# A change to a kernel

A Trainium2 kernel in Tile. Each change is traced through the code before it is run; then its result is given, and at the end why.

## The inputs

From the reference program:

~~~python
D_MODEL = 1024
BATCH = 1
SEQ = 512
DEPTH = 2
DEC_BATCH = 1
DEC_SEQ = 512
PAST_LEN = 128
GRID_W = 64
QBLK = 128
N_MEM = 256
EPS = 1e-6
ROPE_THETA = 10000.0
A_HEADS = 8
A_KV_HEADS = 2
A_GROUP = A_HEADS // A_KV_HEADS
A_DIM = 64
B_HEADS = 4
B_DIM = 64
B_VDIM = 2 * B_DIM
A_Q = A_HEADS * A_DIM
A_KV = A_KV_HEADS * A_DIM
B_QK = B_HEADS * 2 * B_DIM
B_V = B_HEADS * B_VDIM
EVEN_IN = A_Q + 2 * A_KV + 2 * B_QK + B_V
EVEN_MIX = A_HEADS * A_DIM + B_HEADS * B_VDIM
C_HEADS = 16
C_Q_RANK = 384
C_KV_RANK = 256
C_NOPE = 64
C_ROPE = 32
C_VDIM = 64
ODD_IN = C_Q_RANK + C_KV_RANK + C_ROPE
C_MIX = C_HEADS * C_VDIM
X_HEADS = 4
X_DIM = D_MODEL // X_HEADS
D_FF = ((-(-8 * D_MODEL // 3) + 255) // 256) * 256
N_EVEN = (DEPTH + 1) // 2
N_ODD = DEPTH // 2
kernel_name = 'hybrid_gqa_diff_mla_encoder'
~~~

The reference program's inputs, by name, type and shape:

~~~text
x_prompt: float32 [1, 512, 1024]
x_sample: float32 [1, 512, 1024]
mem_prompt: float32 [1, 256, 1024]
mem_sample: float32 [1, 256, 1024]
norm_mix: float32 [2, 1024]
e_w_in: float32 [1, 1024, 2304]
e_q_norm: float32 [1, 64]
e_k_norm: float32 [1, 64]
e_lam_q1: float32 [1, 64]
e_lam_k1: float32 [1, 64]
e_lam_q2: float32 [1, 64]
e_lam_k2: float32 [1, 64]
e_subln: float32 [1, 128]
e_w_out: float32 [1, 1024, 1024]
o_w_in: float32 [1, 1024, 672]
o_q_norm: float32 [1, 384]
o_kv_norm: float32 [1, 256]
o_w_uq: float32 [1, 384, 1536]
o_w_ukv: float32 [1, 256, 2048]
o_w_out: float32 [1, 1024, 1024]
norm_cross: float32 [2, 1024]
norm_mem: float32 [2, 1024]
w_cq: float32 [2, 1024, 1024]
w_ckv: float32 [2, 1024, 2048]
w_co: float32 [2, 1024, 1024]
norm_ffn: float32 [2, 1024]
w_gu: float32 [2, 1024, 5632]
w_down: float32 [2, 2816, 1024]
final_norm: float32 [1024]
~~~

## The kernel

This version passes the check below. Parts that the changes do not touch are left out, as marked.

~~~python
import math
from itertools import chain
from contextlib import ExitStack
import concourse.bass as bass
import concourse.tile as tile
from concourse import mybir
from concourse._compat import with_exitstack
F32 = mybir.dt.float32
F32R = mybir.dt.float32r
F16 = mybir.dt.float16
I32 = mybir.dt.int32
AF = mybir.ActivationFunctionType
ALU = mybir.AluOpType
AX = mybir.AxisListType
MUL, ADD, SUB = ALU.mult, ALU.add, ALU.subtract
D = 1024
T = 512
KC = 8
NMEM = 256
NFF = 22
EPS = 1e-6
LAM_INIT = 0.8 - 0.6 * math.exp(-0.3 * 0)
MLA_SCALE = 96.0 ** -0.5
SLOPES = [2.0 ** (-2 * (h + 1)) for h in range(4)]
G_MIX, G_CROSS, G_MEM, G_FFN, G_FIN, G_OQ, G_OKV, G_SUB, G_AE, G_AO, G_AK = (
    0, 16, 32, 48, 64, 72, 75, 77, 78, 79, 80)
N_G = 81
@with_exitstack
def trunk_kernel(ctx, tc, xt, memt, gains, lams, w_in0, w_out0, w_in1, w_uq, w_ukv, w_out1,
# ... lines 30 to 32 left out
    PSUM = bass.MemoryType.PSUM
    pool = lambda name, bufs, **k: ctx.enter_context(tc.tile_pool(name=name, bufs=bufs, **k))
# ... lines 35 to 48 left out
    def nm(s):
        uid[0] += 1
        return f"{s}{uid[0]}"
    def u_tile(grp, k, dt=F32R):
        return u2.tile([128, T], dt, tag=f"u{grp}{k // 4}", name=nm("u"))
    def f_tile():
        return f_p.tile([128, T], F32, tag="f", name=nm("f"))
    def psum(p, tag):
        return p.tile([128, T], F32, tag=tag, name=nm(tag))
    pg = lambda: psum(ps_g, "pg")
    pss = lambda: psum(ps_s, "pss")
    pt_ = lambda: psum(ps_t, "pt")
    pa = lambda: psum(ps_a, "pa")
    def raw(ap):
        return ap.bitcast(F32)
    def dram(shape):
        return dr.tile(shape, F32, tag=nm("d"), name=nm("dram"))
    dma = nc.sync.dma_start
    ident = cn.tile([128, 128], F32, name="ident")
    gn = cn.tile([128, N_G], F32, name="gn")
    nc.scalar.dma_start(gn, gains)
    blk = cn.tile([128, 8], F32, name="blk")
    cols = cn.tile([128, 8], F32, name="cols")
# ... lines 72 to 74 left out
    def split(hi, lo, f, eng=None):
        nc.scalar.copy(hi, f)
        (eng or nc.vector).tensor_tensor(out=lo, in0=f, in1=raw(hi), op=SUB)
    def load_w(src, n=1024, first=False):
        r = wr_p.tile([128, 1024], F32, tag="wr", name=nm("wr"))
        h = wh_p.tile([128, 1024], F32R, tag="wh", name=nm("wh"))
        l = wl_p.tile([128, 1024], F32R, tag="wl", name=nm("wl"))
        step = 256 if first else n
        for c in range(0, n, step):
            cs = slice(c, c + step)
            dma(r[:, cs], src[:, cs])
            nc.scalar.copy(h[:, cs], r[:, cs])
            (nc.vector if first else nc.gpsimd).tensor_tensor(out=l[:, cs], in0=r[:, cs],
                                                              in1=raw(h[:, cs]), op=SUB)
        return lambda i, n=1: (h[:, i * 128:(i + n) * 128], l[:, i * 128:(i + n) * 128])
    def gemm(ps, ws, xs):
        n = len(ws)
        for i, ((wh, wl), (xh, xl)) in enumerate(zip(ws, xs)):
            nc.tensor.matmul(ps, lhsT=wh, rhs=xh, start=(i == 0), stop=False)
            nc.tensor.matmul(ps, lhsT=wh, rhs=xl, start=False, stop=False)
            nc.tensor.matmul(ps, lhsT=wl, rhs=xh, start=False, stop=(i == n - 1))
    def newton(ps, n, inv, who=""):
        v = sm.tile([128, 4 if who else 32], F32, tag="v" + who, name=nm("v"), bufs=1)[:, :n]
        y = sm.tile([128, 4 if who else 32], F32, tag="y" + who, name=nm("y"), bufs=1)[:, :n]
        z = sm.tile([128, 4 if who else 32], F32, tag="z" + who, name=nm("z"), bufs=1)[:, :n]
# ... lines 100 to 110 left out
    def rstd(*args, **kw):
        return rstd_begin(*args, **kw)()
    def rstd_begin(ssq, dim, tmp=None, px=pa, who="", fac=None, inv=None, cols=None):
# ... lines 114 to 127 left out
        def end():
            p2 = px()
            for t in range(4):
                ts = slice(t * 128, (t + 1) * 128)
                nc.tensor.transpose(p2[:, ts], e[:, ts], ident)
            r = r_p.tile([128, T], F32, tag="r" + who, name=nm("r"), bufs=1 if who else 4)
            nc.scalar.copy(r, p2)
            return r
        return end
    def rstd_both(ssqs, dim, e):
# ... lines 138 to 147 left out
        for b in range(2):
# ... lines 149 to 152 left out
            r = r_p.tile([128, T], F32, tag="r", name=nm("r"), bufs=4)
# ... lines 154 to 175 left out
    class Stats:
        def __init__(self):
            self.t = None
        def add(self, f, eng=None, sq=None):
            first = self.t is None
            if first:
                self.t = r_p.tile([128, T], F32, tag="ssq", name=nm("ssq"), bufs=2)
            q = self.t if first else f_tile()
            if sq:
                sq.tensor_tensor(out=q, in0=f, in1=f, op=MUL)
            else:
                nc.scalar.activation(q, f, AF.Square)
            if not first:
                self.last = (eng or nc.gpsimd).tensor_tensor(out=self.t, in0=self.t, in1=q, op=ADD)
    def gsplit(f, g, grp, k):
        hi, lo = u_tile(grp, k), u_tile(grp, k)
        nc.scalar.activation(hi, f, AF.Copy, scale=gn[:, g:g + 1])
        nc.vector.scalar_tensor_tensor(out=lo, in0=f, scalar=gn[:, g:g + 1], in1=raw(hi), op0=MUL,
                                       op1=SUB)
        return hi, lo
    def run(gen):
        for _ in gen:
            pass
    def woven(main, fill, ratio):
        due = 0.0
        for c in main:
            yield c
            due += c * ratio
            while due > 0:
                got = next(fill, None)
                if got is None:
                    break
                yield got
                due -= got
    def weave(main, fill, ratio):
        run(woven(main, fill, ratio))
    def until(fill, done):
        while not done():
            next(fill)
    res = [[xt[m][:, b * T:(b + 1) * T] for m in range(KC)] for b in range(2)]
    xs = [[None] * KC, [None] * KC]
    R = [None, None]
    def load_x(at, g, ws):
        st = [Stats(), Stats()]
        for m in range(KC):
            if m == 1:
                ws.append(load_w(w_in0[1], first=True))
            for b in range(2):
                f = u_tile("B", m, F32)
                dma(f, res[b][m])
                if (b, m) == (0, 0):
                    ws.append(load_w(w_in0[0], first=True))
                if (b, m) == (1, 2):
                    dma(ident, ident_d)
                    dma(blk, blk_d)
                xs[b][m] = gsplit(f, g + m, "AC"[b], m)
                st[b].add(f, nc.vector if b else None, nc.gpsimd if b else None)
        R[:] = rstd_both([x.t for x in st], D,
                         at.tile([128, 2 * T], F32, tag="pt", name=nm("e"), bufs=4))
    def spill(b, m, f):
        d = dram([128, T])
        dma(d, f)
        res[b][m] = d
    def new_x(b, m, f, g, st, grp):
        spill(b, m, f)
        st.add(f)
        xs[b][m] = gsplit(f, g + m, grp, m)
    def proj_residual(b, wsrc, os_, put, ms=range(KC)):
        st = Stats()
        for m in ms:
            w = load_w(wsrc[m])
            rt = f_p.tile([128, T], F32, tag="res", name=nm("res"), bufs=1)
            dma(rt, res[b][m])
            p = pg()
            gemm(p, [w(k) for k in range(KC)], os_)
            f = f_tile()
            nc.vector.tensor_tensor(out=f, in0=p, in1=rt, op=ADD)
            put(m, f, st)
            yield 5.2
        R[b] = st
    def next_x(b, g, grp):
        return lambda m, f, st: new_x(b, m, f, g, st, grp)
    rms = [None, None]
    def settle(b, px, fac=None, begin=False):
        if isinstance(R[b], Stats):
            inv = None
            if fac is None:
                inv = rms[b] = sm.tile([128, 4], F32, tag="rms", name=nm("rms"), bufs=2)
            R[b] = rstd_begin(R[b].t, D, px=px, fac=fac, inv=inv)
        if callable(R[b]) and not begin:
            R[b] = R[b]()
    kd = [[None] * KC, [None] * KC]
    vd = [[[None] * 2 for _ in range(4)] for _ in range(2)]
    Rm = [None]
    def mem_norm():
        st = Stats()
        for m in range(KC):
            f = f_tile()
            dma(f, memt[m])
            st.add(f)
            yield
        Rm[0] = rstd_begin(st.t, D, px=pg, cols=mr)
        yield
        Rm[0] = Rm[0]()
# ... lines 280 to 324 left out
    def token_major(hi, lo, f):
        p = pg()
        for t in range(4):
            nc.tensor.transpose(p[:, t * 128:(t + 1) * 128], f[:, t * 128:(t + 1) * 128], ident)
        nc.scalar.copy(hi, p)
        nc.vector.tensor_tensor(out=lo, in0=p, in1=raw(hi), op=SUB)
    def token_major_pair(v0, v1, f, p):
        for t in range(4):
            nc.tensor.transpose(p[:, t * 128:(t + 1) * 128], f[:, t * 128:(t + 1) * 128], ident)
        pv = p.rearrange("p (k v e) -> p k v e", k=4, v=2)
        for v, x in enumerate((v0, v1)):
            xv = x.rearrange("p (k s e) -> p k s e", k=4, s=2)
            nc.scalar.copy(xv[:, :, 0], pv[:, :, v])
            nc.vector.tensor_tensor(out=xv[:, :, 1], in0=pv[:, :, v], in1=raw(xv[:, :, 0]), op=SUB)
    def new_o(of, grp, os_):
        k = len(os_)
        hi, lo = u_tile(grp, k), u_tile(grp, k)
        split(hi, lo, of, nc.gpsimd)
        os_.append((hi, lo))
    def softmax(at, s, n, dist=None, slope=1.0, early=False):
        mn = sm.tile([128, 1], F32, tag="mx", name=nm("mx"))
        su = sm.tile([128, 1], F32, tag="su", name=nm("su"))
        rs = sm.tile([128, 1], F32, tag="rs", name=nm("rs"))
        p = at.tile([128, T], F32, tag="p", name=nm("p"), bufs=3)[:, :n]
# ... lines 349 to 358 left out
    def scale_p(p, rs):
        nc.gpsimd.tensor_scalar(out=p, in0=p, scalar1=rs, scalar2=1.0, op0=MUL, op1=MUL)
    def transpose_p(p, nk, ph, pl):
        t = pt_()
        for k in range(nk):
            nc.tensor.transpose(t[:, k * 128:(k + 1) * 128], p[:, k * 128:(k + 1) * 128], ident)
        tv = t[:, :nk * 128].rearrange("p (k q) -> p k q", k=nk)
        nc.scalar.copy(ph, tv)
        nc.vector.tensor_tensor(out=pl, in0=tv, in1=raw(ph), op=SUB)
    def pt_tiles(at):
        return [at.tile([128, 1024], F32R, tag="pt", name=nm("ptt"), bufs=4) for _ in range(2)]
    def qtile(at):
        return at.tile([128, T], F32R, tag="q", name=nm("q"), bufs=nq[0])
    def ktile(at):
        x = at.tile([128, 2 * T], F32R, tag="kk", name=nm("kk"), bufs=2)
        return x, x[:, :T], x[:, T:]
    nq, nv = [3], [3]
    def vtile(at):
        return at.tile([128, T], F32R, tag="vt", name=nm("vt"), bufs=nv[0])
    def twice(rows, n):
        return rows.unsqueeze(1).broadcast_to([rows.shape[0], 2, n])
    def av64(half, pv, pth, ptl, v):
        o = pv[:, half * 256:(half + 1) * 256]
        for k in range(4):
            vk = v[:, k * 128:(k + 1) * 128]
            nc.tensor.matmul(o, lhsT=vk, rhs=pth[:, k * 256:(k + 1) * 256], start=(k == 0),
                             stop=False)
            nc.tensor.matmul(o, lhsT=vk, rhs=ptl[:, k * 256:(k + 1) * 256], start=False,
                             stop=(k == 3))
    def attend64(at, score, v, of, row, early=False):
        pv = pa()
        for half in range(2):
            pth, ptl = pt_tiles(at)
            for j in range(2):
                t = half * 2 + j
                s = pss()
                score(s, t)
                p, rs = softmax(at, s, T, early=early)
                scale_p(p, rs)
                view = lambda x: x.rearrange("p (k q) -> p k q", k=4)[:, :, j * 128:(j + 1) * 128]
                transpose_p(p, 4, view(pth), view(ptl))
                yield 1.4
            av64(half, pv, pth, ptl, v)
        sh = f_p.tile([128, T], F32, tag="sh", name=nm("sh"), bufs=1)[0:64]
        nc.scalar.copy(sh, pv[64:128])
        nc.vector.tensor_tensor(out=of[row:row + 64], in0=pv[0:64], in1=sh, op=ADD)
    sqA = [[dram([128, 2, 2, T]) for _ in range(2)] for _ in range(2)]
    skA = [dram([64, 2, 2, T]) for _ in range(2)]
    svA = [dram([2, 128, T]) for _ in range(2)]
    sqB = [[dram([128, 2, T]) for _ in range(4)] for _ in range(2)]
    skB = [[dram([128, 2, T]) for _ in range(4)] for _ in range(2)]
    svB = [[dram([2, 128, T]) for _ in range(4)] for _ in range(2)]
    def hl2(at):
        x = at.tile([128, 2 * T], F32R, tag="hl", name=nm("hl"), bufs=2)
        return x, x[:, :T], x[:, T:]
    def tt(eng, out, a, b, op):
        eng.tensor_tensor(out=out, in0=a, in1=b, op=op)
    def in_proj_even(at, first_w):
        cs = at.tile([128, 2 * T], F32, tag="kk", name="ropeA", bufs=2)
        cos, sin = cs[:, :T], cs[:, T:]
        def tmp():
            return at.tile([128, T], F32, tag="p", name=nm("tmp"), bufs=3)
        def hl_():
            return [at.tile([128, T], F32R, tag="vt", name=nm("hl"), bufs=3) for _ in range(2)]
        def tmp2():
            return at.tile([128, T], F32, tag="q", name=nm("tmp"), bufs=nq[0])
        def big():
            return at.tile([128, 1024], F32, tag="pt", name=nm("e"), bufs=4)
        def chunk(m, b, w):
            p = pss() if m == 1 else pg()
            gemm(p, [w(k) for k in range(KC)], xs[b])
            return p
        def rot(a, b_, neg):
            x, y = tmp(), tmp()
            tt(nc.gpsimd, x, a, cos, MUL)
            tt(nc.gpsimd, y, b_, sin, MUL)
            tt(nc.vector, x, x, y, SUB if neg else ADD)
            return x
# ... lines 437 to 476 left out
        for g in range(2):
            eob = []
            for i in range(2):
                w = load_w(w_in0[2 + 2 * g + i])
                e = at.tile([128, 1024], F32, tag="pt", name=nm("eo"), bufs=4)
# ... lines 482 to 494 left out
            for b in range(2):
# ... lines 496 to 499 left out
                for i in range(2):
# ... lines 501 to 505 left out
                    dma(sqA[b][g][:, i, 1], raw(lo))
    def in_proj_diff(at, done):
        def chunk(m, b, w):
            p = pt_() if m == 6 and b else pg()
            gemm(p, [w(k) for k in range(KC)], xs[b])
            return p
# ... lines 512 to 535 left out
    def make_lambda():
        l = f_tile()[:, :256].rearrange("p (i e) -> p i e", i=4)
        dma(l, lams.partition_broadcast(128))
        z = f_tile()[:, :128].rearrange("p (i e) -> p i e", i=2)
        for i in range(2):
            tt(nc.vector, z[:, i], l[:, 2 * i], l[:, 2 * i + 1], MUL)
        s = cn.tile([128, 2], F32, name="lams")
        nc.vector.tensor_reduce(out=s, in_=z, axis=AX.X, op=ADD)
        nc.scalar.activation(s, s, AF.Exp)
        tt(nc.vector, neglam_c, s[:, 1:2], s[:, 0:1], SUB)
        nc.vector.tensor_scalar(out=neglam_c, in0=neglam_c, scalar1=LAM_INIT, scalar2=None, op0=SUB)
        neglam[0] = neglam_c
    nc.vector.tensor_scalar(out=gsub, in0=gn[:, G_SUB:G_SUB + 1], scalar1=1.0 - LAM_INIT,
                            scalar2=None, op0=MUL)
    def attn_gqa(at, b, os_, grp):
        for kv in range(2):
# ... lines 552 to 554 left out
            for pair in range(2):
                of = f_p.tile([128, T], F32, tag="of", name=nm("of"), bufs=1)
# ... lines 557 to 559 left out
                    def score(s, t):
                        lh = q[:, t * 128:(t + 1) * 128]
                        nc.tensor.matmul(s, lhsT=lh, rhs=khh, start=True, stop=False)
                        nc.tensor.matmul(s, lhsT=lh, rhs=kll, start=False, stop=True)
                    yield from attend64(at, score, v, of, 64 * i)
                new_o(of, grp, os_)
    def attn_diff(at, b, tab, h, os_, grp):
        if True:
            vh, vl = vtile(at), vtile(at)
            dma(raw(vh), svB[b][h][0])
            dma(raw(vl), svB[b][h][1])
            st = []
            for c in range(2):
                q, (kk, khh, kll), r0 = qtile(at), ktile(at), 64 * c
                dma(raw(q), sqB[b][h][r0:r0 + 64].rearrange("d s n -> (d s) n"))
                dma(raw(kk), twice(skB[b][h][r0:r0 + 64].rearrange("d s n -> d (s n)"), 2 * T))
                st.append((q, khh, kll))
            pv = pa()
            for half in range(2):
                pth, ptl = pt_tiles(at)
                for j in range(2):
                    t = half * 2 + j
                    pr = []
                    for c in range(2):
                        q, khh, kll = st[c]
                        s = pss()
                        lh = q[:, t * 128:(t + 1) * 128]
                        nc.tensor.matmul(s, lhsT=lh, rhs=khh, start=True, stop=False)
                        nc.tensor.matmul(s, lhsT=lh, rhs=kll, start=False, stop=True)
                        c0 = 384 - 128 * t
                        pr.append(softmax(at, s, T, tab[:, c0:c0 + T], SLOPES[h]))
                    (p0, r0), (p1, r1) = pr
                    scale_p(p0, r0)
                    nc.vector.tensor_scalar(out=r1, in0=r1, scalar1=neglam[0], scalar2=None,
                                            op0=MUL)
                    nc.vector.scalar_tensor_tensor(out=p0, in0=p1, scalar=r1, in1=p0, op0=MUL,
                                                   op1=ADD)
                    view = lambda x: x.rearrange("p (k q) -> p k q", k=4)[:, :, j * 128:
                                                                          (j + 1) * 128]
                    transpose_p(p0, 4, view(pth), view(ptl))
                    yield 2.4
                o = pv[:, half * 256:(half + 1) * 256]
                for k in range(4):
                    gemm_k(o, vh[:, k * 128:(k + 1) * 128], vl[:, k * 128:(k + 1) * 128],
                           pth[:, k * 256:(k + 1) * 256], ptl[:, k * 256:(k + 1) * 256], k == 0,
                           k == 3)
            of = f_p.tile([128, T], F32, tag="of", name=nm("of"), bufs=1)
            nc.scalar.copy(of, pv)
            tmp = lambda: at.tile([128, T], F32, tag="p", name=nm("q"), bufs=3)
            q = tmp()
            nc.scalar.activation(q, of, AF.Square)
            r = rstd(q, 128, tmp, who="a")
            nc.vector.scalar_tensor_tensor(out=of, in0=of, scalar=gsub, in1=r, op0=MUL, op1=MUL)
            new_o(of, grp, os_)
    def gemm_k(o, wh, wl, xh, xl, first, last, **k):
        nc.tensor.matmul(o, lhsT=wh, rhs=xh, start=first, stop=False, **k)
        nc.tensor.matmul(o, lhsT=wh, rhs=xl, start=False, stop=False, **k)
        nc.tensor.matmul(o, lhsT=wl, rhs=xh, start=False, stop=last, **k)
# ... lines 618 to 622 left out
    def mla_in(at):
        cs = at.tile([128, 2 * T], F32, tag="kk", name="ropeK", bufs=2)
# ... lines 625 to 646 left out
        def c_tile(m):
            if m < 3:
                return at.tile([128, 2 * T], F32, tag="pt", name=nm("c"), bufs=4)
            return at.tile([128, T], F32, tag="q", name=nm("c"), bufs=nq[0])
        for lo_m, hi_m, gb, dim in ((0, 3, G_OQ, 384), (3, 5, G_OKV, 256)):
# ... lines 652 to 665 left out
            rs = rstd_both([x.t for x in st], dim,
                           at.tile([128, 2 * T], F32, tag="pt", name=nm("e"), bufs=4))
            for b in range(2):
                r = rs[b]
                for i, f in enumerate(c[b]):
# ... lines 671 to 675 left out
                    hi, lo = u_tile(g_, k_), u_tile(g_, k_)
                    split(hi, lo, f, nc.gpsimd if lo_m and b else None)
                    c_hl[b][lo_m + i] = (hi, lo)
        return c_hl
    def mla_up(at, c_hl, done):
        def qn(w, i, j):
            for b in range(2):
                p = pg()
                gemm(p, [w(i * 3 + k) for k in range(3)], c_hl[b][0:3])
                hl, hi, lo = hl2(at)
                nc.scalar.activation(hi, p, AF.Copy, scale=MLA_SCALE)
                nc.vector.scalar_tensor_tensor(out=lo, in0=p, scalar=MLA_SCALE, in1=raw(hi),
                                               op0=MUL, op1=SUB)
                dma(sqn[b][j], raw(hl))
                yield 1.95
        def keys(w, i, j):
            for b in range(2):
                p = pg()
                gemm(p, [w(i * 2 + k) for k in range(2)], c_hl[b][3:5])
                hl, hi, lo = hl2(at)
                split(hi, lo, p)
                dma(skn[b][j], raw(hl))
                yield 1.4
        def values(w, u):
            wv = [w(4 + 2 * k, 2) for k in range(2)]
            for b in range(2):
                for tp in range(2):
# ... lines 703 to 707 left out
                            gemm_k(p[:, j * 256:(j + 1) * 256], xh, xl, *wv[k], k == 0, k == 1)
                    for j in range(2):
                        t = tp * 2 + j
                        x = at.tile([128, 2 * T], F32R, tag="hl", name=nm("hl"), bufs=2)[:, :T]
                        xv = x.rearrange("p (h s e) -> p h s e", h=4, s=2)
                        pv = p[:, j * 256:(j + 1) * 256].rearrange("p (h e) -> p h e", h=4)
                        nc.scalar.copy(xv[:, :, 0], pv)
                        nc.vector.tensor_tensor(out=xv[:, :, 1], in0=pv, in1=raw(xv[:, :, 0]),
                                                op=SUB)
# ... lines 717 to 719 left out
        def rope_q(g):
            w = load_w(w_uq[4 + g][:, :768], 768)
            cs = at.tile([128, 2 * T], F32, tag="kk", name=nm("ropeC"), bufs=2)
            cos, sin = cs[:, :T], cs[:, T:]
            dma(cos, rope_c[0])
            dma(sin, rope_c[1])
            for b in range(2):
# ... lines 727 to 731 left out
                for i in range(2):
                    x, y = f_tile(), f_tile()
                    tt(nc.vector, x, eo[i], cos, MUL)
                    tt(nc.vector, y, eo[1 - i], sin, MUL)
                    tt(nc.gpsimd, x, x, y, SUB if i == 0 else ADD)
                    hl, hi, lo = hl2(at)
                    split(hi, lo, x)
                    dma(sqr[b][g][:, i], raw(hl))
                yield 3.9
        for u in range(4):
            j = 2 * u
            w = load_w(w_uq[j // 2][:, :768], 768)
            for i in range(2):
                yield from qn(w, i, j + i)
            if u % 2 == 0:
                yield from rope_q(u // 2)
            w = load_w(w_ukv[j // 2])
            for i in range(2):
                yield from keys(w, i, j + i)
            yield from values(w, u)
            done.append(u)
    def mla_kr(at, b):
        kr = at.tile([128, T], F32R, tag="kr", name=nm("kr"), bufs=1)
        dma(raw(kr), skr[b].rearrange("p i s k n -> (p i s k) n"))
        return kr
    def mla_attn(at, b, kr, js, os_, grp):
        for j in js:
            of = f_p.tile([128, T], F32, tag="of", name=nm("of"), bufs=1)
            for i in range(2):
                h = 2 * j + i
                q, (kk, khh, kll), qr, v, r0 = qtile(at), ktile(at), qtile(at), vtile(at), 64 * i
                dma(raw(q), sqn[b][j][r0:r0 + 64].rearrange("d s n -> (d s) n"))
                dma(raw(kk), twice(skn[b][j][r0:r0 + 64].rearrange("d s n -> d (s n)"), 2 * T))
                r0 = 16 * (h % 8)
                dma(raw(qr), twice(sqr[b][h // 8][r0:r0 + 16].rearrange("p i s n -> (p i s) n"), T))
                dma(raw(v), svn[b][h // 4][h % 4])
                def score(s, t):
                    ts = slice(t * 128, (t + 1) * 128)
                    nc.tensor.matmul(s, lhsT=q[:, ts], rhs=khh, start=True, stop=False)
                    nc.tensor.matmul(s, lhsT=q[:, ts], rhs=kll, start=False, stop=False)
                    nc.tensor.matmul(s, lhsT=qr[:, ts], rhs=kr, start=False, stop=True)
                yield from attend64(at, score, v, of, 64 * i, True)
            new_o(of, grp, os_)
    def cross_q(at, l, b, h, qs):
        ps = []
        for i in range(2):
            w = load_w(w_cq[l, 2 * h + i])
            p = pg()
            gemm(p, [w(k) for k in range(KC)], xs[b])
            ps.append(p)
            settle(b, pa if b else pg, begin=(i == 0))
            if h > 0 or i == 1:
                for p in ps:
                    f = f_tile()
                    nc.vector.scalar_tensor_tensor(out=f, in0=p, scalar=1.0 / 16, in1=R[b],
                                                   op0=MUL, op1=MUL)
                    _, hi, lo = hl2(at)
                    split(hi, lo, f)
                    qs.append((hi, lo))
                ps = []
            yield 5.2
    def cross(at, l, b, os_, grp, tail):
        qs = []
        yield from cross_q(at, l, b, 0, qs)
        for h in range(4):
            nxt = []
            fill = cross_q(at, l, b, h + 1, nxt) if h < 3 else tail
            yield from woven(cross_attn(at, l, b, h, qs, os_, grp), fill, 1.0 if h < 3 else 2.0)
            yield from fill
            qs = nxt
    def cross_attn(at, l, b, h, qs, os_, grp):
        if True:
# ... lines 804 to 810 left out
            for tp in range(2):
# ... lines 812 to 821 left out
                for j in range(2):
                    t = tp * 2 + j
                    p, rs = softmax(at, s[:, j * 256:(j + 1) * 256], 256, early=True)
                    scale_p(p, rs)
                    view = lambda x: x.rearrange("p (k q) -> p k q", k=2)[:, :, t * 128:
                                                                          (t + 1) * 128]
                    transpose_p(p, 2, view(pth), view(ptl))
                yield 2.0
            for i in range(2):
# ... lines 831 to 835 left out
                of = f_p.tile([128, T], F32, tag="of", name=nm("of"), bufs=1)
                nc.vector.tensor_copy(of, pv)
                new_o(of, grp, os_)
                yield 2.6
    def after_mixing(at, l, w_out, o, first, x_ops):
        oc = [[], []]
        x, y = ("A", "C") if l == 0 else ("C", "A")
        run(first)
        run(cross(at, l, 0, oc[0], "B",
                  proj_residual(1, w_out, o[1], next_x(1, G_CROSS + 8 * l, x))))
        run(cross(at, l, 1, oc[1], y, proj_residual(0, w_co[l], oc[0], x_ops.put0)))
        return oc[1]
    def lhs_ops(gw, src0, src1, n, add, sub, want=(1, 2, 3, 4, 5, 6, 7)):
        r0 = wr_p.tile([128, 1024], F32, tag="wr", name=nm("wr"))[:, :2 * n]
        dma(r0, src0)
        if want != (1, 2):
            r1 = wr_p.tile([128, 1024], F32, tag="wr", name=nm("wr"))[:, :2 * n]
            dma(r1, src1)
        ops = {}
        a, c = slice(0, n), slice(n, 2 * n)
        if 1 in want:
            h0 = wh_p.tile([128, 1024], F32R, tag="wh", name=nm("wh"))[:, :2 * n]
            l0 = wl_p.tile([128, 1024], F32R, tag="wl", name=nm("wl"))[:, :2 * n]
            split(h0, l0, r0, sub)
            ops[1], ops[2] = (h0[:, a], l0[:, a]), (h0[:, c], l0[:, c])
        def half(i, x, tag):
            if i in want:
                h, lo = [gw.tile([128, T], F32R, tag=tag + t, name=nm(tag))[:, :n] for t in "hl"]
                split(h, lo, x, sub)
                ops[i] = h, lo
        def comb(x, y, op):
            z = gw.tile([128, T], F32, tag="ws", name=nm("ws"), bufs=3)[:, :n]
            tt(add, z, x, y, op)
            return z
        if want == (1, 2):
            return ops
        s1 = comb(r1[:, a], r1[:, c], ADD)
        half(5, s1, "s1")
        s2 = comb(s1, r0[:, a], SUB)
        half(6, s2, "s2")
        if 3 in want:
            half(3, comb(r0[:, c], s2, SUB), "s4")
        if 7 in want:
            half(7, comb(r0[:, a], r1[:, a], SUB), "s3")
        half(4, r1[:, c], "a22")
        return ops
    def product(i, A, B, ps, first):
        n = len(B[i])
        for k in range(n):
            wh, wl = (x[:, k * 128:(k + 1) * 128] for x in A[i])
            gemm_k(ps, wh, wl, *B[i][k], first and k == 0, k == n - 1, skip_group_check=True)
        return ps
    CHAIN = {1: 0, 6: 0, 7: 0, 4: 0, 5: 1, 3: 1, 2: 2}
    class Banks:
        def __init__(self, A, B, tags=(pg, pss, pt_)):
            self.A, self.B, self.ps, self.tags = A, B, [None] * 3, tags
        def __call__(self, i):
            j = CHAIN[i]
            first = self.ps[j] is None
            if first:
                self.ps[j] = self.tags[j]()
            return product(i, self.A, self.B, self.ps[j], first)
    class XOps:
        def __init__(self, l):
            self.l, self.Rc, self.x0 = l, [None, None], [None] * KC
            self.B = {i: [None] * 4 for i in range(1, 8)}
            self.x, self.y = ("A", "C") if l == 0 else ("C", "A")
        def gain(self, out, b, m, f):
            if self.Rc[b] is None:
                self.Rc[b] = R[b]
            g = G_FFN + 8 * self.l + m
            nc.vector.scalar_tensor_tensor(out=out, in0=f, scalar=gn[:, g:g + 1], in1=self.Rc[b],
                                           op0=MUL, op1=MUL)
        def put0(self, m, f, st):
            spill(0, m, f)
            st.add(f)
            hi, lo = u_tile(self.x, m), u_tile(self.x, m)
            xg = f_tile()
            self.gain(xg, 0, m, f)
            self.x0[m] = dram([128, T])
            dma(self.x0[m], xg)
            split(hi, lo, xg)
            self.B[1 + m // 4][m % 4] = (hi, lo)
        def put1(self, gp):
            def put(m, f, st):
                spill(1, m, f)
                st.add(f)
                k = m % 4
                if k < 3:
                    xg = gp.tile([128, T], F32, tag="c", name=nm("xg"), bufs=5)
                else:
                    xg = f_p.tile([128, T], F32, tag="of" if m < 4 else "sh", name=nm("xg"), bufs=1)
                self.gain(xg, 1, m, f)
                def operand(i, f):
                    if i == 3:
                        hl = u_tile("B", 4), u_tile("B", 4)
                    elif k == 1:
                        hl = [gp.tile([128, T], F32R, tag="x", name=nm("x"), bufs=8)
                              for _ in range(2)]
                    else:
                        grp, half = {0: ("B", 0), 2: (self.y, 0), 3: (self.y, 4)}[k]
                        hl = u_tile(grp, half), u_tile(grp, half)
                    split(*hl, f, nc.gpsimd if k > 1 and i in (4, 7) else None)
                    self.B[i][k] = hl
                stage = lambda: gp.tile([128, T], F32, tag="ws", name=nm("xs"), bufs=3)
                x0 = gp.tile([128, T], F32, tag=("s1", "s2", "s4", "s3")[k] + "hl"[m // 4],
                             name=nm("x0"))
                dma(x0, self.x0[m])
                if m < 4:
                    t1 = stage()
                    tt(nc.vector, t1, xg, x0, SUB)
                    operand(5, t1)
                    self.keep = xg, t1
                    return
                (x12, t1), x22 = self.keep, xg
                operand(3, x22)
                t2 = stage()
                tt(nc.vector, t2, x22, t1, SUB)
                operand(6, t2)
                t3 = stage()
                tt(nc.gpsimd, t3, x22, x12, SUB)
                operand(7, t3)
                t4 = stage()
                tt(nc.gpsimd, t4, x0, t2, SUB)
                operand(4, t4)
            return put
    def ffn(l, oc, ops, g_next):
        x, y = ops.x, ops.y
        hd = {i: [dram([128, T]) for _ in range(NFF // 2)] for i in range(1, 8)}
        with tc.tile_pool(name=f"gp{l}", bufs=1) as gp:
            proj = proj_residual(1, w_co[l], oc, ops.put1(gp), (0, 4, 1, 5, 2, 6, 3, 7))
            next(proj)
            settle(0, pa, rms[0], begin=True)
            next(proj)
            settle(0, pa, rms[0])
            early = []
            for i, _ in enumerate(proj):
                if i == 3:
                    early.append(batch0_first(l, gp, ops.B, 0))
            early.append(batch0_first(l, gp, ops.B, 1))
            gate_up(l, gp, ops.B, hd, early)
            down(l, gp, x, y, hd, g_next)
    def batch0_first(l, gp, B, c):
        P = Banks(lhs_ops(gp, w_gu[l, 2 * c], None, 512, None, nc.vector, (1, 2)), B, (pss, pg, pt_))
        p1 = f_tile()
        nc.scalar.copy(p1, P(1))
        g0 = r_p.tile([128, T], F32, tag="ra", name=nm("g0"), bufs=1) if c == 0 else f_tile()
        tt(nc.vector, g0, P(2), p1, ADD)
        return P, g0
    def gate_up(l, gp, B, hd, early):
        ctile = lambda: gp.tile([128, T], F32, tag="c", name=nm("c"), bufs=5)
        for c in range(NFF):
            A = lhs_ops(gp, w_gu[l, 2 * c], w_gu[l, 2 * c + 1], 512, nc.gpsimd if c else nc.vector, nc.vector,
                        (5, 6, 3, 7, 4) if c < 2 else (1, 2, 5, 6, 3, 7, 4))
            up = [f_tile(), f_tile()]
            P, S, g = Banks(A, B), {}, [None, None]
            if c < 2:
                P, g[0] = early[c]
                P.A = A
            def keep(i):
                S[i] = ctile()
                nc.scalar.copy(S[i], P(i))
            def c11():
                g[0] = ctile()
                tt(nc.vector, g[0], P(2), S[1], ADD)
            def c12():
                tt(nc.vector, S[6], P(3), S[6], ADD)
                g[1] = S[6]
            def c21():
                tt(nc.vector, up[0], P(4), R[0], MUL)
            if c >= 2:
                keep(1)
                c11()
            if c:
                keep(6)
                keep(5)
                keep(7)
                c12()
            else:
                keep(5)
                settle(1, pa, rms[1], begin=True)
                keep(6)
                c12()
                settle(1, pa, rms[1])
                keep(7)
            c21()
            tt(nc.gpsimd, up[1], S[7], S[5], ADD)
            tt(nc.gpsimd, up[1], up[1], R[1], MUL)
            for b in range(2):
                tt(nc.vector, g[b], g[b], R[b], MUL)
                nc.scalar.activation(g[b], g[b], AF.Silu)
                tt(nc.gpsimd, up[b], up[b], g[b], MUL)
            j = c // 2
            tmp = lambda t: f_p.tile([128, T], F32, tag=t, name=nm("t"), bufs=1)
            if c % 2 == 0:
                b11, b12 = up
                t1 = tmp("of")
                tt(nc.vector, t1, b12, b11, SUB)
                dma(hd[1][j], b11)
                dma(hd[5][j], t1)
            else:
                b21, b22 = up
                t2, t4 = tmp("sh"), tmp("res")
                tt(nc.vector, t2, b22, t1, SUB)
                tt(nc.vector, b12, b22, b12, SUB)
                tt(nc.vector, t4, b21, t2, SUB)
                for i, f in ((2, b21), (3, b22), (6, t2), (7, b12), (4, t4)):
                    dma(hd[i][j], f)
    def down(l, gp, x, y, hd, g_next):
        st = [Stats(), Stats()]
        tile_ = lambda p, t, n: [p.tile([128, T], F32, tag=t, name=nm("acc"), bufs=k)
                                 for k in (n,) * min(n, 7)]
        spare = tile_(r_p, "ra", 1) + tile_(r_p, "r", 4)[:2] + tile_(f_p, "f", 5)[:1]
        spare += tile_(gp, "c", 5) + tile_(gp, "x", 8)
        acc = [spare[4 * q:4 * q + 4] for q in range(4)]
        into = {1: 0, 2: 0, 6: 1, 3: 1, 4: 2, 7: 3, 5: 3}
        rows = lambda q: ((0, q), (1, q), (0, q + 4), (1, q + 4))
        for gi, c0 in enumerate((0, 4, 10, 16)):
            hk = 3 if gi else 2
            order = (1, 2, 6, 5, 7, 3, 4) if gi else (1, 2, 5, 6, 3, 7, 4)
            last = gi == 3
            if last and g_next is None:
                order = (1, 2, 6, 7, 4, 5, 3)
            home = {1: (x, 0), 2: (x, 4), 3: (y, 0)}
            home.update({5: (y, 4), 6: ("B", 0), 7: ("B", 4)} if gi else
                        {5: (x, 0), 6: (x, 4), 7: ("B", 4), 4: (y, 4)})
            B = {i: [None] * hk for i in range(1, 8)}
            def two(i, j):
                g_, k_ = home[i] if i in home else [(x, 0), (x, 4), (y, 0)][j]
                B[i][j] = (u_tile(g_, k_), u_tile(g_, k_))
            for i in order:
                for j in range(hk):
                    two(i, j)
                    hi, lo = B[i][j]
                    load = dma(raw(lo), hd[i][c0 // 2 + j])
                    if i == 3:
                        loaded = load.ins
                    nc.scalar.copy(hi, raw(lo))
                    tt(nc.gpsimd if i in (7, 4) and gi else nc.vector, lo, raw(lo), raw(hi), SUB)
            if last and g_next is None:
                return down_last(l, gp, B, acc, into, rows, st)
            for q in range(4):
                n = hk * 128
                with tc.issue_after(loaded) if gi == 0 and q == 1 else ExitStack():
                    A = lhs_ops(gp, w_down[l, gi, q, :, :2 * n], w_down[l, gi, q + 4, :, :2 * n],
                                n, nc.vector, nc.gpsimd)
                a = acc[q]
                if gi == 0:
                    for f, (b, m) in zip(a, rows(q)):
                        dma(f, res[b][m])
                P = Banks(A, B)
                for i in order:
                    f = a[into[i]]
                    tt(nc.vector, f, P(i), f, ADD)
                if not last:
                    continue
                for f, (b, m) in zip(a, rows(q)):
                    new_x(b, m, f, g_next, st[b], "AB"[b])
        for b in range(2):
            R[b] = rstd(st[b].t, D)
    def down_last(l, gp, B, acc, into, rows, st):
        src = lambda q: (w_down[l, 3, q, :, :768], w_down[l, 3, q + 4, :, :768], 384)
        def final(b, outs):
            for m, o in outs:
                if m in (2, 5):
                    tt(nc.gpsimd, o, o, R[b], MUL)
                    nc.scalar.mul(o, o, gn[:, G_FIN + m:G_FIN + m + 1])
                else:
                    nc.vector.scalar_tensor_tensor(out=o, in0=o, in1=R[b],
                                                   scalar=gn[:, G_FIN + m:G_FIN + m + 1],
                                                   op0=MUL, op1=MUL)
                dma(yt[b, m], o)
        outs = [[], []]
        def sums(q, A, b, order):
            P = Banks(A, B)
            for i in order:
                f = acc[q][into[i]]
                tt(nc.vector, f, P(i), f, ADD)
            for f, (b_, m) in zip(acc[q], rows(q)):
                if b_ == b:
                    st[b].add(f, nc.vector if q == 3 else None)
                    outs[b].append((m, f))
        first = lambda q, A: sums(q, A, 0, (1, 2, 6, 7, 4))
        second = lambda q, A: sums(q, A, 1, (5, 3))
        ops = lambda q, *want: lhs_ops(gp, *src(q), nc.vector, nc.gpsimd, *want)
        for q in range(3):
            A = ops(q)
# ... lines 1123 to 1135 left out
    with ExitStack() as es:
        at = es.enter_context(tc.tile_pool(name="at0", bufs=4))
        warm = at.tile([128, T], F16, tag="p", name="warm", bufs=3)
# ... lines 1139 to 1145 left out
        tab = at.tile([128, 896], F16, tag="tab", name="tab", bufs=1)
        dma(tab, alibi_d)
        done = []
        diff = chain(in_proj_diff(at, done), cross_kv(0, at), cross_kv(1, at))
        weave(in_proj_even(at, first_w), diff, 0.5)
        o = [[], []]
        weave(attn_gqa(at, 0, o[0], "B"), diff, 1.1)
        for h in range(4):
            until(diff, lambda: h in done)
            weave(attn_diff(at, 0, tab, h, o[0], "B"), diff, 1.3)
        weave(attn_gqa(at, 1, o[1], "C"), diff, 1.5)
        for h in range(4):
            weave(attn_diff(at, 1, tab, h, o[1], "C"), diff, 1.5)
        run(diff)
        ops = XOps(0)
        oc = after_mixing(at, 0, w_out0, o, proj_residual(0, w_out0, o[0], next_x(0, G_CROSS, "A")), ops)
    ffn(0, oc, ops, G_MIX + 8)
    with ExitStack() as es:
        at = es.enter_context(tc.tile_pool(name="at1", bufs=4))
        nq[0], nv[0] = 4, 2
        c_hl = mla_in(at)
        done = []
        up = mla_up(at, c_hl, done)
        o = [[], []]
        until(up, lambda: 0 in done)
        kr = mla_kr(at, 0)
        for u in range(4):
            until(up, lambda: u in done)
            weave(mla_attn(at, 0, kr, range(2 * u, 2 * u + 2), o[0], "B"), up, 1.0)
        first = proj_residual(0, w_out1, o[0], next_x(0, G_CROSS + 8, "C"))
        weave(mla_attn(at, 1, mla_kr(at, 1), range(8), o[1], "A"), first, 0.30)
        ops = XOps(1)
        oc = after_mixing(at, 1, w_out1, o, first, ops)
    ffn(1, oc, ops, None)
def _tiles(w):
    import numpy as np
    k, n = w.shape
    return np.ascontiguousarray(
        w.reshape(k // 128, 128, n // 128, 128).transpose(2, 1, 0, 3)).reshape(n // 128, 128, k)
def _arrays(inp):
# ... lines 1186 to 1190 left out
    def col(v):
        return v.reshape(-1, 128).T
    gq, gk = a["e_q_norm"][0], a["e_k_norm"][0]
    gains = np.concatenate([
# ... lines 1195 to 1197 left out
        col(a["o_kv_norm"][0]), col(a["e_subln"][0]), col(np.tile(gq[0::2], 4)),
        col(np.tile(gq[1::2], 4)), col(np.concatenate([gk[0::2]] * 2 + [gk[1::2]] * 2))], axis=1)
# ... lines 1200 to 1227 left out
    gu = np.stack([_tiles(a["w_gu"][l]) for l in range(2)])
    w_gu = gu.reshape(2, 2, 22, 128, 1024).transpose(0, 2, 1, 3, 4).reshape(2, 44, 128, 1024)
# ... lines 1230 to 1236 left out
    def per_layer(x):
        return np.stack([_tiles(x[l]) for l in range(2)])
# ... lines 1239 to 1241 left out
    def freqs(n):
        return (10000.0 ** (-np.arange(n, dtype=f) / f(n))).astype(f)
# ... lines 1244 to 1247 left out
    rope_a = np.stack([np.tile(fn(ang).T, (4, 1)) for fn in (np.cos, np.sin)]).astype(f)
    ang = pos.astype(f)[:, None] * freqs(16)
    c, s = np.cos(ang).T.astype(f), np.sin(ang).T.astype(f)
    rope_c = np.stack([np.tile(c, (8, 1)), np.tile(s, (8, 1))]) * f(MLA_SCALE)
    rope_k = np.stack([np.tile(c, (4, 1)), np.concatenate([-s, s, -s, s])])
# ... lines 1253 to 1261 left out
        w_cq=per_layer(a["w_cq"]), w_ckv=w_ckv, w_co=per_layer(a["w_co"]),
        w_gu=w_gu, w_down=w_down, ident=np.eye(128, dtype=f), blk=blk, rope_a=rope_a,
        rope_c=rope_c, rope_k=rope_k, alibi=alibi)
    return {k: np.ascontiguousarray(v) for k, v in got.items()}
def kernel(**inputs):
# ... lines 1267 to 1273 left out
    for name, v in _arrays(inputs).items():
        arrays[f"in_{name}_dram"] = v
        args.append(nc.dram_tensor(f"in_{name}_dram", v.shape, _mybir.dt.from_np(v.dtype),
                                   kind="ExternalInput").ap())
    args.append(nc.dram_tensor("out_0_dram", (2, 8, 128, 512), _mybir.dt.float32,
# ... lines 1279 to 1285 left out
~~~

## The check

Each version is built for the chip and then run in the instruction-level simulator with its race detector on. The run must end, and the outputs must be finite and agree with the reference within bounds. A version can fail by a data race, a semaphore race, a deadlock, NaN or inf, wrong values, a read of memory that it has not written, or a refusal by the build. The simulator fills memory that was never written with NaN and refuses most reads of bytes that still belong to an earlier tile. Tile gives a tile its slot at its first write; tiles of one tag take their slots in the order in which the code first writes them, while other ready work may be reordered; a deadlock over slots is found when the kernel is built.

## Change 1, to the kernel above

~~~diff
--- before.py
+++ after.py
@@ -75,10 +75,16 @@
     def split(hi, lo, f, eng=None):
         nc.scalar.copy(hi, f)
         (eng or nc.vector).tensor_tensor(out=lo, in0=f, in1=raw(hi), op=SUB)
-    def load_w(src, n=1024, first=False):
+    los = {}
+    def load_w(src, n=1024, first=False, key=None):
         r = wr_p.tile([128, 1024], F32, tag="wr", name=nm("wr"))
         h = wh_p.tile([128, 1024], F32R, tag="wh", name=nm("wh"))
         l = wl_p.tile([128, 1024], F32R, tag="wl", name=nm("wl"))
+        if key in los:
+            dma(r, src)
+            dma(raw(l), los.pop(key))
+            nc.scalar.copy(h, r)
+            return lambda i, n=1: (h[:, i * 128:(i + n) * 128], l[:, i * 128:(i + n) * 128])
         step = 256 if first else n
         for c in range(0, n, step):
             cs = slice(c, c + step)
@@ -86,6 +92,9 @@
             nc.scalar.copy(h[:, cs], r[:, cs])
             (nc.vector if first else nc.gpsimd).tensor_tensor(out=l[:, cs], in0=r[:, cs],
                                                               in1=raw(h[:, cs]), op=SUB)
+        if key is not None:
+            los[key] = d = dram([128, 1024])
+            dma(d, raw(l))
         return lambda i, n=1: (h[:, i * 128:(i + n) * 128], l[:, i * 128:(i + n) * 128])
     def gemm(ps, ws, xs):
         n = len(ws)
@@ -240,10 +249,10 @@
         spill(b, m, f)
         st.add(f)
         xs[b][m] = gsplit(f, g + m, grp, m)
-    def proj_residual(b, wsrc, os_, put, ms=range(KC)):
+    def proj_residual(b, wsrc, name, os_, put, ms=range(KC)):
         st = Stats()
         for m in ms:
-            w = load_w(wsrc[m])
+            w = load_w(wsrc[m], key=(name, m))
             rt = f_p.tile([128, T], F32, tag="res", name=nm("res"), bufs=1)
             dma(rt, res[b][m])
             p = pg()
@@ -408,8 +417,8 @@
     sqB = [[dram([128, 2, T]) for _ in range(4)] for _ in range(2)]
     skB = [[dram([128, 2, T]) for _ in range(4)] for _ in range(2)]
     svB = [[dram([2, 128, T]) for _ in range(4)] for _ in range(2)]
-    def hl2(at):
-        x = at.tile([128, 2 * T], F32R, tag="hl", name=nm("hl"), bufs=2)
+    def hl2(at, tag="hl"):
+        x = at.tile([128, 2 * T], F32R, tag=tag, name=nm("hl"), bufs=4 if tag == "pt" else 2)
         return x, x[:, :T], x[:, T:]
     def tt(eng, out, a, b, op):
         eng.tensor_tensor(out=out, in0=a, in1=b, op=op)
@@ -678,11 +687,15 @@
                     c_hl[b][lo_m + i] = (hi, lo)
         return c_hl
     def mla_up(at, c_hl, done):
+        turn = [0]
+        def up_hl():
+            turn[0] += 1
+            return hl2(at, "pt" if not done and turn[0] % 3 else "hl")
         def qn(w, i, j):
             for b in range(2):
                 p = pg()
                 gemm(p, [w(i * 3 + k) for k in range(3)], c_hl[b][0:3])
-                hl, hi, lo = hl2(at)
+                hl, hi, lo = up_hl()
                 nc.scalar.activation(hi, p, AF.Copy, scale=MLA_SCALE)
                 nc.vector.scalar_tensor_tensor(out=lo, in0=p, scalar=MLA_SCALE, in1=raw(hi),
                                                op0=MUL, op1=SUB)
@@ -692,7 +705,7 @@
             for b in range(2):
                 p = pg()
                 gemm(p, [w(i * 2 + k) for k in range(2)], c_hl[b][3:5])
-                hl, hi, lo = hl2(at)
+                hl, hi, lo = up_hl()
                 split(hi, lo, p)
                 dma(skn[b][j], raw(hl))
                 yield 1.4
@@ -708,7 +721,7 @@
                             gemm_k(p[:, j * 256:(j + 1) * 256], xh, xl, *wv[k], k == 0, k == 1)
                     for j in range(2):
                         t = tp * 2 + j
-                        x = at.tile([128, 2 * T], F32R, tag="hl", name=nm("hl"), bufs=2)[:, :T]
+                        x = up_hl()[0][:, :T]
                         xv = x.rearrange("p (h s e) -> p h s e", h=4, s=2)
                         pv = p[:, j * 256:(j + 1) * 256].rearrange("p (h e) -> p h e", h=4)
                         nc.scalar.copy(xv[:, :, 0], pv)
@@ -734,7 +747,7 @@
                     tt(nc.vector, x, eo[i], cos, MUL)
                     tt(nc.vector, y, eo[1 - i], sin, MUL)
                     tt(nc.gpsimd, x, x, y, SUB if i == 0 else ADD)
-                    hl, hi, lo = hl2(at)
+                    hl, hi, lo = up_hl()
                     split(hi, lo, x)
                     dma(sqr[b][g][:, i], raw(hl))
                 yield 3.9
@@ -775,7 +788,7 @@
     def cross_q(at, l, b, h, qs):
         ps = []
         for i in range(2):
-            w = load_w(w_cq[l, 2 * h + i])
+            w = load_w(w_cq[l, 2 * h + i], key=("q", l, h, i))
             p = pg()
             gemm(p, [w(k) for k in range(KC)], xs[b])
             ps.append(p)
@@ -842,8 +855,8 @@
         x, y = ("A", "C") if l == 0 else ("C", "A")
         run(first)
         run(cross(at, l, 0, oc[0], "B",
-                  proj_residual(1, w_out, o[1], next_x(1, G_CROSS + 8 * l, x))))
-        run(cross(at, l, 1, oc[1], y, proj_residual(0, w_co[l], oc[0], x_ops.put0)))
+                  proj_residual(1, w_out, ("mix", l), o[1], next_x(1, G_CROSS + 8 * l, x))))
+        run(cross(at, l, 1, oc[1], y, proj_residual(0, w_co[l], ("co", l), oc[0], x_ops.put0)))
         return oc[1]
     def lhs_ops(gw, src0, src1, n, add, sub, want=(1, 2, 3, 4, 5, 6, 7)):
         r0 = wr_p.tile([128, 1024], F32, tag="wr", name=nm("wr"))[:, :2 * n]
@@ -938,7 +951,7 @@
                     split(*hl, f, nc.gpsimd if k > 1 and i in (4, 7) else None)
                     self.B[i][k] = hl
                 stage = lambda: gp.tile([128, T], F32, tag="ws", name=nm("xs"), bufs=3)
-                x0 = gp.tile([128, T], F32, tag=("s1", "s2", "s4", "s3")[k] + "hl"[m // 4],
+                x0 = gp.tile([128, T], F32, tag=("s4", "s3", "s4", "a22")[k] + "hl"[m // 4],
                              name=nm("x0"))
                 dma(x0, self.x0[m])
                 if m < 4:
@@ -963,7 +976,7 @@
         x, y = ops.x, ops.y
         hd = {i: [dram([128, T]) for _ in range(NFF // 2)] for i in range(1, 8)}
         with tc.tile_pool(name=f"gp{l}", bufs=1) as gp:
-            proj = proj_residual(1, w_co[l], oc, ops.put1(gp), (0, 4, 1, 5, 2, 6, 3, 7))
+            proj = proj_residual(1, w_co[l], ("co", l), oc, ops.put1(gp), (0, 4, 1, 5, 2, 6, 3, 7))
             next(proj)
             settle(0, pa, rms[0], begin=True)
             next(proj)
@@ -972,8 +985,10 @@
             for i, _ in enumerate(proj):
                 if i == 3:
                     early.append(batch0_first(l, gp, ops.B, 0))
+                if i == 4:
+                    rest = lhs_ops(gp, w_gu[l, 0], w_gu[l, 1], 512, nc.vector, nc.vector, (5, 6))
             early.append(batch0_first(l, gp, ops.B, 1))
-            gate_up(l, gp, ops.B, hd, early)
+            gate_up(l, gp, ops.B, hd, early, rest)
             down(l, gp, x, y, hd, g_next)
     def batch0_first(l, gp, B, c):
         P = Banks(lhs_ops(gp, w_gu[l, 2 * c], None, 512, None, nc.vector, (1, 2)), B, (pss, pg, pt_))
@@ -982,11 +997,13 @@
         g0 = r_p.tile([128, T], F32, tag="ra", name=nm("g0"), bufs=1) if c == 0 else f_tile()
         tt(nc.vector, g0, P(2), p1, ADD)
         return P, g0
-    def gate_up(l, gp, B, hd, early):
+    def gate_up(l, gp, B, hd, early, rest):
         ctile = lambda: gp.tile([128, T], F32, tag="c", name=nm("c"), bufs=5)
         for c in range(NFF):
             A = lhs_ops(gp, w_gu[l, 2 * c], w_gu[l, 2 * c + 1], 512, nc.gpsimd if c else nc.vector, nc.vector,
-                        (5, 6, 3, 7, 4) if c < 2 else (1, 2, 5, 6, 3, 7, 4))
+                        {0: (3, 7, 4), 1: (5, 6, 3, 7, 4)}.get(c, (1, 2, 5, 6, 3, 7, 4)))
+            if c == 0:
+                A.update(rest)
             up = [f_tile(), f_tile()]
             P, S, g = Banks(A, B), {}, [None, None]
             if c < 2:
@@ -1158,7 +1175,7 @@
             weave(attn_diff(at, 1, tab, h, o[1], "C"), diff, 1.5)
         run(diff)
         ops = XOps(0)
-        oc = after_mixing(at, 0, w_out0, o, proj_residual(0, w_out0, o[0], next_x(0, G_CROSS, "A")), ops)
+        oc = after_mixing(at, 0, w_out0, o, proj_residual(0, w_out0, ("mix", 0), o[0], next_x(0, G_CROSS, "A")), ops)
     ffn(0, oc, ops, G_MIX + 8)
     with ExitStack() as es:
         at = es.enter_context(tc.tile_pool(name="at1", bufs=4))
@@ -1172,7 +1189,7 @@
         for u in range(4):
             until(up, lambda: u in done)
             weave(mla_attn(at, 0, kr, range(2 * u, 2 * u + 2), o[0], "B"), up, 1.0)
-        first = proj_residual(0, w_out1, o[0], next_x(0, G_CROSS + 8, "C"))
+        first = proj_residual(0, w_out1, ("mix", 1), o[0], next_x(0, G_CROSS + 8, "C"))
         weave(mla_attn(at, 1, mla_kr(at, 1), range(8), o[1], "A"), first, 0.30)
         ops = XOps(1)
         oc = after_mixing(at, 1, w_out1, o, first, ops)
~~~

### Trace

1. The hunks, in order.
   - `load_w`: new dict `los` and argument `key`. A hit loads `r` and `raw(l)` by DMA and copies `h`. A first visit stores `l` to a new DRAM tile.
   - `proj_residual`: new positional `name`, key `(name, m)`.
   - `hl2`: a `tag`, with bufs 4 for "pt" and 2 otherwise.
   - `mla_up`: `up_hl` alternates tags "pt" and "hl" in qn, keys, values and rope_q.
   - `cross_q`: key `("q", l, h, i)`.
   - `after_mixing`: names `("mix", l)` and `("co", l)`.
   - `put1`: x0 tags become s4, s3, s4, a22.
   - `ffn`: name `("co", l)`, plus an early `lhs_ops` for (5, 6) at i == 4, passed on as `rest`.
   - `gate_up`: takes `rest`; c = 0 wants (3, 7, 4).
   - The two top-level `first` calls gain names.

2. Arguments first. `proj_residual(b, wsrc, name, os_, put, ms)` has five printed calls: two in `after_mixing`, one in `ffn`, two at the bottom. All five pass the name third. In the body `name=nm("res")` is a keyword of `tile`, and `key=(name, m)` reads the parameter. `gate_up` is called once, with `rest` last, and `rest` is bound because remaining trips i = 0..5 include 4.

3. Does a hit return the right matrix? Key ("mix", 0): batch 0 stores m = 0..7 from `w_out0` during `run(first)`, and batch 1 pops m = 0..7 of the same `w_out0` as the tail of `cross(…, 0, …)`. For l = 1 `first` uses `w_out1`, is woven with `mla_attn`, and is finished by `run(first)` before cross starts. Key ("co", l): batch 0 uses `w_co[l]` as the tail of the second cross; `yield from fill` drains it at h = 3. Then `ffn` pops in the order 0, 4, 1, 5, 2, 6, 3, 7, all present. Key ("q", l, h, i): cross b = 0 stores eight, cross b = 1 pops the same eight. With key None, `None in los` is False, as no None is ever inserted.

4. Shapes and bytes. `w_cq`, `w_co` and the mixing weights have K = 1024 (EVEN_MIX = 512 + 512, C_MIX = 16 · 64), and `gemm` takes w(0..7), so n = 1024 fills the whole `l` before `dma(d, raw(l))`. `d` is [128, 1024] F32, the size of `raw(l)`. On the hit `h` is recomputed by the same scalar copy of the same `r`, so h and l equal the first visit's bits. DMA into `raw()` of an F32R tile that a matmul then reads is also how `qtile` is filled. Added DRAM is 48 tiles of 512 KiB, 24 MiB in all, against 24 GiB of HBM per core pair.

5. Could the reload overtake the store? The Trainium skill (DMA: Bandwidth & Descriptors) warns that two DMAs are not ordered by sharing a queue and that the reader must wait on the writer's completion semaphore. Here `d` is a tile with one write and one read, so the dependency is tracked and a wait is emitted, just as `spill` and the later `dma(rt, res[b][m])` are handled. No other tile takes its bytes. The store also reads `l` before the wl slot is released. The store waits for the gpsimd subtraction, whose inputs are all earlier in program order, so the sync queue stalls but no cycle forms.

6. Slots of wr, wh, wl on a hit: each tag gets one tile, as before; only the writer of l changes. `l` may be written before `h`, but they have different tags.

7. `up_hl`: turn 1 gives pt, 2 pt, 3 hl, 4 pt, and so on while `done` is empty. The tile is [128, 2T] F32R, 4096 bytes, the same as `pt_tiles`, with bufs 4 in both. Do pt tiles overlap the attention's? `until(up, lambda: 0 in done)` runs u = 0 whole before `mla_kr` and `mla_attn`. The resume that appends 0 goes on into u = 1's qn, where `not done` is False, so the tag is hl. Every pt tile of u = 0 is written, sent out by one DMA and free, so the attention's first `pt_tiles` get slots. Before them, `mla_in` used pt for c tiles and e; `split` reads c last there and returns before up starts. Some lines of `mla_in`, `rope_q` and `values` are left out, but eo is read into x and y before the hl tile, so two held pt tiles would still leave two.

8. In `values`, `up_hl()[0][:, :T]` is the same F32R slice as before; xv and pv have unchanged shapes. The closing DMA is in unprinted lines and takes x by a name that still exists.

9. put1's x0 tags, pool gp with bufs 1: m = 0 s4h, 4 s4l, 1 s3h, 5 s3l, 2 s4h, 6 s4l, 3 a22h, 7 a22l. m = 2 reuses m = 0's slot. Is m = 0's x0 still held? For m < 4 its only reader is `tt(nc.vector, t1, xg, x0, SUB)`, and `self.keep` keeps xg and t1, not x0. m = 6 reuses m = 4's, whose reader is t4 in the same put. Both are free by then. All are [128, T] at 4 bytes, so the tags do not grow.

10. `rest` timing: two `next` calls do m = 0, 4; i = 0..5 are m = 1, 5, 2, 6, 3, 7. At i == 4 m = 3 is finished. `lhs_ops(…, (5, 6))` loads r0 and r1, skips `1 in want`, then writes s1 (ws), s1h/s1l, s2 (ws), s2h/s2l, and skips 3, 7 and 4. No x0 uses s1 or s2 any more, so those four slots are fresh.

11. Does the ws tag (bufs 3) jam? t1 of m = 3 is held in `keep`. s1 and s2 take the other two slots, left by m = 6's stages, whose readers all precede. At m = 7, t2 needs a slot: s1 is released after half 5 and the s2 comb, neither of which reads a tile of m = 7. t3 takes s2's slot after its split. t2 releases t1(3), and t4 takes that. In the ws tag itself no wait points forward. The wr tiles r0 and r1 are read only by those combs, and wr has three slots, so m = 7's `load_w` can proceed in the third.

12. Lifetime of `rest`: s1h/s1l stay live until P(5) of c = 0, s2h/s2l until P(6). Writes in between: batch0_first(1) wants (1, 2) and its `lhs_ops` uses only wr/wh/wl; c = 0's (3, 7, 4) writes s4, s3, a22, after the x0 readers. `half(5)` and `half(6)` there are skipped, so nothing claims the occupied slots. c = 1's s1h waits for c = 0's P(5), which is earlier code.

13. Values at c = 0: s1 = r1a + r1c and s2 = s1 − r0a are rebuilt from the same `w_gu[l, 0]` and `w_gu[l, 1]`, then 3 = r0c − s2, 7 = r0a − r1a, 4 = r1c. `A.update(rest)` adds 5 and 6 before `P.A = A`, so keep(5), keep(6), P(3), keep(7), P(4) all find operands. P(1) and P(2) were already accumulated early. The PSUM chains and tags are untouched.

14. Operand legality: the new combs and splits run on vector and scalar over SBUF tiles that all start at partition 0. No new gpsimd operand lies in PSUM.

15. Weighing: the riskiest new access is the bufs=1 s1/s2 operands held from i == 4 into `gate_up`. The moved x0 tags and `if i in want` close it. The DRAM round trip of `l` closes on tile tracking and matching keys. No fault follows from the printed lines, so the forecast is that the version passes; the remaining risk lies in hidden lines of `mla_up`.

Verdict before the run: it passes the check (chance of passing: 90 in 100).

### Result

The version passed the check. It also gave the right result on a Trainium2 chip.

## Why change 1 passed

A near version deadlocked:

~~~text
DeadlockException: Deadlock detected!
Tile acc3537_13567 (needed by I-13865, InstDMACopy from kernel.py::1101) is waiting for a slot of tag 'x' of pool 'gp0' (bufs=8); all of that tag's slots are held by x2768_9871, x2769_9872, x2784_9925, x2785_9926, x2787_9931, x2788_9932, x2790_9937, x2791_9938.
Tile acc3522_13552 (needed by I-13680, InstDMACopy from kernel.py::1101) is waiting for a slot of tag 'ra' of pool 'r' (bufs=1); all of that tag's slots are held by g02833_10078.
Tile x02875_10217 (needed by I-10218, InstDMACopy from kernel.py::956) is waiting for a slot of tag 'a22l' of pool 'gp0' (bufs=1); all of that tag's slots are held by a222864_10172.
[cut]
~~~

From that version to this one:

~~~diff
--- before.py
+++ after.py
@@ -987,5 +987,5 @@
                     early.append(batch0_first(l, gp, ops.B, 0))
                 if i == 4:
-                    rest = lhs_ops(gp, w_gu[l, 0], w_gu[l, 1], 512, nc.vector, nc.vector, (5, 6, 3, 7, 4))
+                    rest = lhs_ops(gp, w_gu[l, 0], w_gu[l, 1], 512, nc.vector, nc.vector, (5, 6))
             early.append(batch0_first(l, gp, ops.B, 1))
             gate_up(l, gp, ops.B, hd, early, rest)
@@ -1001,7 +1001,8 @@
         ctile = lambda: gp.tile([128, T], F32, tag="c", name=nm("c"), bufs=5)
         for c in range(NFF):
-            A = rest if c == 0 else lhs_ops(
-                gp, w_gu[l, 2 * c], w_gu[l, 2 * c + 1], 512, nc.gpsimd, nc.vector,
-                (5, 6, 3, 7, 4) if c < 2 else (1, 2, 5, 6, 3, 7, 4))
+            A = lhs_ops(gp, w_gu[l, 2 * c], w_gu[l, 2 * c + 1], 512, nc.gpsimd if c else nc.vector, nc.vector,
+                        {0: (3, 7, 4), 1: (5, 6, 3, 7, 4)}.get(c, (1, 2, 5, 6, 3, 7, 4)))
+            if c == 0:
+                A.update(rest)
             up = [f_tile(), f_tile()]
             P, S, g = Banks(A, B), {}, [None, None]
~~~

The easiest place to break is operand 4 of the first `gate_up` trip. In `put1`, the last x0 (m = 7, k = 3) takes tag `a22l`, one slot. The early `lhs_ops` runs at i == 4, after m = 3 and before m = 7.

The near version asked there for `(5, 6, 3, 7, 4)`, so `half(4, r1[:, c], "a22")` took `a22l` first. That tile is read only by `c21`'s `P(4)`, whose later products need `B[4][3]`. That operand comes from `t4`, which reads x0 of m = 7, which waits for `a22l`. The message names this pair: x02875_10217 waits for `a22l`, held by a222864_10172. The waits on `ra` (held by g02833_10078) and on the eight `x` slots are likely consequences, since those holders are read in the stalled `gate_up`.

Here the early call wants only `(5, 6)`, whose `s1` and `s2` tags no x0 uses any more. `{0: (3, 7, 4), ...}` builds the rest after m = 7, so x0 is written first in `a22l` and is freed once `t4` has read it.

The deciding rule is the stated one that tiles of one tag get slots in the order the code first writes them. The lines supply the cycle and the message confirms it. The near version built no program; this one was right on the chip.

The trace in hindsight. Steps 9, 10 and 12 decided it: the x0 tag map, the early call that "skips 3, 7 and 4", and `(3, 7, 4)` written "after the x0 readers". Step 11's count of the three ws slots holds.

Step 7 is false in one clause, "eo is read into x and y before the hl tile": at i = 1 `rope_q` reads `eo[1]` and `eo[0]` again, after the first `up_hl()`. The step's fallback, two of the four pt slots left, depends on eo's unprinted tag. Steps 7 and 8 lean on left-out lines of `mla_in`, `rope_q` and `values`.

The result settles those doubts, as well as the `los` round trip through DRAM, which also gave right values on the chip.

To carry over. When operand building moves ahead of the last use of a shared one-slot tag, check for each tag it takes whether a later first write of that tag must happen before the new holder's last reader can run.
